# A change to a kernel

A Trainium2 kernel in raw Bass. Each change is traced through the code before it is run; then its result is given, and at the end why.

## The inputs

From the reference program:

~~~python
D_MODEL = 1024
BATCH = 1
SEQ = 512
DEPTH = 1
N_MEM = 256
EPS = 1e-6
GLA_HEADS = 4
GLA_DK = D_MODEL // (2 * GLA_HEADS)
GLA_DV = D_MODEL // GLA_HEADS
GLA_RANK = 16
GLA_GATE_NORM = 16.0
GLA_CHUNK = 64
DSA_HEADS = 8
DSA_KV_HEADS = 2
DSA_HD = D_MODEL // DSA_HEADS
IDX_HEADS = 8
IDX_DIM = 64
TOPK_MAX = 256
Q_BLOCK = 128
REL_BUCKETS = 32
REL_MAX_DIST = 128
X_HEADS = 4
X_HD = D_MODEL // X_HEADS
N_BRANCH = 3
SPLIT_SIZES = (
    GLA_HEADS * GLA_DK,
    GLA_HEADS * GLA_DK,
    GLA_HEADS * GLA_DV,
    GLA_RANK,
    GLA_HEADS * GLA_DV,
    DSA_HEADS * DSA_HD,
    DSA_KV_HEADS * DSA_HD,
    DSA_KV_HEADS * DSA_HD,
    IDX_HEADS * IDX_DIM,
    IDX_DIM,
    IDX_HEADS,
    DSA_HEADS * DSA_HD,
    X_HEADS * X_HD,
    X_HEADS * X_HD,
    N_BRANCH * D_MODEL,
)
W_IN_COLS = 11352
DEPTH_2 = 2
N_A_LAYERS = DEPTH_2 // 2
N_B_LAYERS = DEPTH_2 - N_A_LAYERS
HEAD_DIM = 64
ROPE_THETA = 10000.0
MLSTM_HEADS = 4
MLSTM_DQK = MLSTM_DV // 2
MLSTM_CHUNK = 64
def setup_inputs(seed=0):
    out = dict(first_inputs(seed))
    for name, value in second_inputs(seed + 1).items():
        if name != "x":
            out[name + "_2"] = value
    return out
def setup_inputs(seed=0):
    import zlib
    import numpy as np
    out = dict(_drawn_inputs(seed))
    spreads = {}
    factors = {'g_mem': 5.444,
     'g_mem_2': 3.64,
     'sinks_b_2': 27.334,
     'b_gla_a': 3.147,
     'g_gla': 2.872,
     'g_mlstm_out_2': 3.06,
     'g_kv_2': 8.0}
    for name, (base, spread) in spreads.items():
        noise = np.random.default_rng([zlib.crc32(name.encode()), seed]).standard_normal(out[name].shape)
        drawn = base * np.exp(spread * noise) if base else spread * noise
        out[name] = __import__('jax').numpy.asarray(drawn.astype(out[name].dtype))
    for name, factor in factors.items():
        out[name] = (out[name] * factor).astype(out[name].dtype)
    return out
~~~

## The kernel

This version passes the check below. Parts that the changes do not touch are left out, as marked.

~~~python
import math
from contextlib import ExitStack
import numpy as np
import concourse.bass as bass
from concourse import mybir
F32 = mybir.dt.float32
F32R = mybir.dt.float32r
I32 = mybir.dt.int32
U32 = mybir.dt.uint32
ALU = mybir.AluOpType
ACT = mybir.ActivationFunctionType
AX = mybir.AxisListType
P = 128
D = 1024
T = 512
NT = T // P
KT = D // P
C = 256
M = 256
EPS = 1e-6
NEG = -1e30
GLA_H, GLA_DK, GLA_DV, GLA_RANK, GLA_NORM = 4, 128, 256, 16, 16.0
# ... lines 23 to 26 left out
ML_H, ML_DK, ML_DV = 4, 96, 192
SOFTCAP = 15.0
SW_H, SW_KV, SW_HD = 12, 4, 64
MEM_H, MEM_HD = 4, 64
# ... lines 31 to 33 left out
TAKEN = -3.4e38
HIDDEN = -3.3e38
# ... lines 36 to 47 stand in the diff
LINE_HEAD = (LINE + 1) * P
TURN = (6.28125, 0.0019350051879882812, 3.0199159795074593e-07)
# ... lines 50 to 57 left out
def slots():
# ... lines 59 to 78 left out
    for c in range(4):
        full("w_in", O_GATES + D + C * c)
# ... lines 81 to 84 left out
    for c in range(4):
        full("w_in", O_GATES + 2 * D + C * c)
# ... lines 87 to 113 left out
class Waits:
    def __init__(self, eng, chain):
        self.eng, self.chain, self.at, self.links = eng, chain, {}, 0
    def next(self, sem, by=1):
        self.at[sem.name] = self.at.get(sem.name, 0) + by
        self.eng.wait_ge(sem, self.at[sem.name])
# ... lines 120 to 123 left out
def build(nc, stream, x_in, mem_in, mem2_in, consts, cols, gposts, wup, gmlb, pos_in, line, out):
    ctx = ExitStack()
    with ctx:
# ... lines 127 to 141 left out
        K = sb("K", [P, K_ALL])
        V = sb("V", [P, V_COLS])
# ... lines 144 to 151 left out
        xp2 = place("xp2", 0, [P, 3, NT, M])
        xpt2 = place("xpt2", 12, [P, 2, 2, T])
        mo = place("mo", 28, [P, 2, T])
        close()
        place, close = region("XR", 16)
        X = place("X", 0, [P, NT, D])
# ... lines 158 to 162 left out
        yhi = place("yhi", 0, [P, KT, T], F32R)
        ylo = place("ylo", 16, [P, KT, T], F32R)
        merged = place("merged", 32, [P, KT, T])
        dhi = place("dhi", 64, [P, KT, T], F32R)
        dlo = place("dlo", 80, [P, KT, T], F32R)
# ... lines 168 to 203 left out
        memx = place("memx", 64, [P, 2, D])
        memxa = place("memxa", 0, [P, 2, D])
        memj = place("memj", 72, [P, 2, D])
# ... lines 207 to 214 left out
        lv = place("lv", 48, [P, NT, ML_H, ML_DV + 1])
# ... lines 216 to 220 left out
        at = place("at", 8, [P, NT, T])
        hm = place("hm", 16, [P, NT, ML_H, ML_DV])
        yahi = place("yahi", 32, [P, KT, T], F32R)
        yalo = place("yalo", 0, [P, KT, T], F32R)
        ljunk = place("ljunk", 94, [P, ML_DV])
# ... lines 226 to 236 left out
        so = place("so", 62, [P, 6, T])
# ... lines 238 to 247 left out
        PS = ctx.enter_context(nc.psum_tensor("PS", [P, 8, 512], F32))
        def col(tensor, a, n=1):
            return tensor[:, a:a + n]
        ident = K[:, K_ID:K_ID + P]
        u64 = K[:, K_U64:K_U64 + P]
        u128 = K[:, K_U128:K_U128 + P]
        ones = K[:, K_ONE:K_ONE + P]
        swa = K[:, K_SWA:K_SWA + C]
        dcm = K[:, K_DCM:K_DCM + P]
        lcm = K[:, K_LCM:K_LCM + P]
# ... lines 258 to 264 stand in the diff
        iwt = small[:, 48:80].rearrange("p (t h) -> p t h", t=NT)
# ... lines 266 to 284 left out
        def score_bank(s):
            bank, at_ = ((4, 0), (5, 0), (6, 0), (5, 384))[s]
            return PS[:, bank, at_:at_ + T - s * P]
        S = {}
# ... lines 289 to 292 left out
        hi_ready = [sem(f"hi_ready{p}") for p in range(2)]
# ... lines 294 to 300 stand in the diff
                gk_ready gkt_ready kt_turned kt_copied att_psum att_ready gla_upd S_ready
# ... lines 302 to 307 left out
                lsc_psum lw_arg lw_exp at_ready num_psum hm_ready hm_sq hm_root hm_done hm_turned
                mem_first rope_arg rope_sin rope_done rope_turned rot_copied ffn_silu ffn_a ffn_hi ffn_lo
                ffo_free ones_ready pos_loaded x_again""".split():
# ... lines 311 to 313 left out
        def _(pe):
# ... lines 315 to 325 left out
            def gemm_features(hi, lo, groups=(0, P), tokens=T, arrival=None):
# ... lines 327 to 329 left out
                for g, c in enumerate(groups):
                    for k in range(KT):
                        if arrival and g == 0:
                            arrival(k)
                        last = three(PS[:, 2 * (m % 2) + g, 0:tokens], k, KT,
                                     (whi[:, p, k, c:c + P], wlo[:, p, k, c:c + P]), (hi[:, k, :], lo[:, k, :]))
                last.then_inc(slot_used[p], 1)
                n, m = n + 1, m + 1
            def gemm_tokens(hi, lo, width=C, tiles=NT, arrival=None):
                nonlocal n, m
                slot_begin()
                p = n % 2
                for t in range(tiles):
                    out_ = PS[:, 2 * (m % 2) + t // 2, (t % 2) * C:(t % 2) * C + width]
                    for k in range(KT):
                        if arrival and t == 0:
                            arrival(k)
                        last = three(out_, k, KT, (hi[:, k, t * P:t * P + P], lo[:, k, t * P:t * P + P]),
                                     (whi[:, p, k, 0:width], wlo[:, p, k, 0:width]))
                last.then_inc(slot_used[p], 1)
                n, m = n + 1, m + 1
# ... lines 351 to 368 left out
            def attention(units, logits, turn, values):
                for u in range(-2, units + 1):
                    if u + 2 < units:
                        if u >= 0:
                            w.next(S["p_exp"])
                        logits(u + 2, 2 * (u % 2)).then_inc(S["lg_psum"], 1)
                    if 0 <= u < units:
                        w.next(S["p_norm"])
                        if u:
                            w.next(S["pt_ready"])
                        turn(u).then_inc(S["p_turned"], 1)
                    if u >= 1:
                        if u == units:
                            w.next(S["pt_ready"])
                        if u >= 2:
                            w.next(S["o_copied"])
                        values(u - 1).then_inc(S["pv_psum"], 1)
                w.next(S["p_exp"], 2)
                w.next(S["o_copied"])
            def memory_attention(heads, parts, values_, cross):
                p_, pt_ = (xp, xpt) if cross else (xp2, xpt2)
                def logits(h, b):
                    ps_ = parts(h)
                    for t in range(NT):
                        for i, (q_, k_, (rows, kt)) in enumerate(ps_):
                            last = nc.tensor.matmul(PS[:, b + t // 2, (t % 2) * C:(t % 2) * C + M],
                                                    q_[rows, kt, t * P:t * P + P], k_[rows, kt, :],
                                                    start=(i == 0), stop=(i == len(ps_) - 1))
                    return last
                def turn(h):
                    for j in range(2):
                        for t in range(NT):
                            last = nc.tensor.transpose(PS[:, 4 + j, t * P:t * P + P], p_[:, h % 3, t, j * P:j * P + P], ident)
                    return last
                def values(h):
                    for v in range(2 if cross else 1):
                        for j in range(2):
                            if cross:
                                last = nc.tensor.matmul(PS[:, 6 + v, :], values_[:, j, h * X_HD + v * P:h * X_HD + v * P + P],
                                                        pt_[:, h % 2, j, :], start=(j == 0), stop=(j == 1))
                            else:
                                r = MEM_HD * (h % 2)
                                last = nc.tensor.matmul(PS[r:r + MEM_HD, 6, :], values_[:, j, h * MEM_HD:h * MEM_HD + MEM_HD],
                                                        pt_[:, h % 2, j, :], start=(j == 0), stop=(j == 1))
                    return last
                attention(heads, logits, turn, values)
# ... lines 415 to 421 left out
            def merge():
                for c in range(4):
                    gemm_features(hhi, hlo)
# ... lines 425 to 435 stand in the diff
            for c in range(4):
# ... lines 437 to 442 left out
            for c in range(4):
                gemm_tokens(hhi, hlo)
# ... lines 445 to 448 left out
            pe.wait_ge(S["gate_w_loaded"], 32)
# ... lines 450 to 519 left out
            gemm_tokens(hhi, hlo)
            stored()
            def logits(u, b):
                qt, heads = u // 4, 2 * (u % 4)
                for i in range(2):
                    last = nc.tensor.matmul(PS[:, b + i, 0:(qt + 1) * P], dq[:, heads + i, qt * P:qt * P + P],
                                            dk[:, heads // 4, 0:(qt + 1) * P], start=True, stop=True)
# ... lines 527 to 539 left out
            attention(4 * NT, logits, turn, values)
# ... lines 541 to 543 left out
            turn_normed(memx, S["memn_ready"])
            for c in range(4):
                gemm_features(mhi, mlo, tokens=M, arrival=None if c else normed)
            for c in range(4):
                gemm_tokens(mhi, mlo, tiles=2)
# ... lines 549 to 551 left out
            memory_attention(X_H, lambda h: [(xq, mk, (slice(0, P), 2 * h + i)) for i in range(2)], mv, True)
# ... lines 553 to 563 stand in the diff
                h0 = w.at[S["hlo_ready"].name]
                w.at[S["hlo_ready"].name] += 4
# ... lines 566 to 604 left out
            gemm_features(hhi, hlo, groups=(0,), arrival=normed)
# ... lines 606 to 662 left out
            def turn_rotated(i):
                w.next(S["rope_done"])
                for j in range(2):
# ... lines 666 to 668 left out
                    for t in range(NT):
                        src = (sqr[:, i - 1] if i else skr)[:, t, j * P:j * P + P]
                        last = nc.tensor.transpose(PS[:, 4 + b % 4, t * P:t * P + P], src, ident)
# ... lines 672 to 674 left out
            gemm_tokens(bhi, blo)
            for c in range(1, 3):
                gemm_tokens(bhi, blo)
# ... lines 678 to 682 left out
            gemm_features(mhi, mlo, tokens=M, arrival=normed)
            gemm_tokens(mhi, mlo, tiles=2)
# ... lines 685 to 699 left out
            def values(h):
# ... lines 701 to 705 left out
                                                spt[:, h % 2, 2 * t + b - 1, :], start=(b == (0 if t else 1)), stop=(b == 1))
# ... lines 707 to 715 stand in the diff
        def _(act):
            w = Waits(act, S["act_chain"])
            n = m = 0
            def copy(out_, in_, scale=1.0, func=ACT.Copy):
                return nc.scalar.activation(out_, in_, func, scale=scale)
            def split(s):
                if s < NS:
                    act.wait_ge(raw_ready[s % 2], 16 * (s // 2 + 1))
                    if s >= 2:
                        act.wait_ge(slot_used[s % 2], s // 2)
                    copy(whi[:, s % 2], raw[:, s % 2]).then_inc(hi_ready[s % 2], 1)
# ... lines 727 to 730 left out
            def taken(instruction):
                nonlocal n, m
                instruction.then_inc(pair_free[m % 2], 1)
                split(n + 2)
# ... lines 735 to 737 left out
            def store_features(dst, c, scale=1.0, tokens=T):
                computed()
                taken(copy(dst[:, 2 * c:2 * c + 2, :], pair()[:, :, 0:tokens], scale))
            def store_tokens(dst, c, scale=1.0, tiles=NT, func=ACT.Copy):
                computed()
                taken(copy(dst[:, :, c * C:(c + 1) * C], pair_tokens()[:, 0:tiles, :], scale, func))
            def passed(splits=True):
                nonlocal n, m
                if splits:
                    split(n + 2)
                n, m = n + 1, m + 1
            def row_roots(src, junk, tiles, out_, arrival, signal):
# ... lines 750 to 760 stand in the diff
                for k in ks:
# ... lines 762 to 768 stand in the diff
                for t in range(NT):
                    last = nc.scalar.activation(junk[:, t, :], banks[:, t, :], ACT.Square, accum_out=part[:, t, c:c + 1])
                last.then_inc(S["o_sq"], 1)
# ... lines 772 to 778 stand in the diff
                for c in range(4):
                    computed()
# ... lines 781 to 789 stand in the diff
            def z_products(o):
# ... lines 791 to 794 left out
            def output_upper(o, c):
                w.next(S["z_prod"])
                copy(yhi[:, 2 * c:2 * c + 2, :], o[:, 2 * c:2 * c + 2, :]).then_inc(S["y_hi"], 1)
            def merge(last=False):
                for c in range(4):
# ... lines 800 to 803 left out
                    passed()
# ... lines 805 to 811 stand in the diff
                        turned(u).then_inc(S["pt_ready"], 1)
                    if u + 2 < units:
                        w.next(S["lg_ready"])
                        exps(u + 2).then_inc(S["p_exp"], 1)
# ... lines 816 to 823 stand in the diff
                        last = nc.scalar.activation(p_[:, h % 3, t, :],
                                                    PS[:, 2 * (h % 2) + t // 2, (t % 2) * C:(t % 2) * C + C], ACT.Exp,
                                                    bias=nmax[:, h % 2, t:t + 1], accum_out=psum_[:, h % 2, t:t + 1])
                    return last
                def output(h):
                    if cross:
# ... lines 830 to 836 stand in the diff
                        w.next(S["relu_used"])
# ... lines 838 to 844 stand in the diff
            split(1)
# ... lines 846 to 865 left out
            nc.scalar.activation(lscr[:, :, :], lscr[:, :, :], ACT.Ln, bias=1.0).then_inc(S["la_exp"], 1)
# ... lines 867 to 884 left out
                copy(go[:, 4:8, t * P:t * P + P], PS[:, 7, :].rearrange("p (v t) -> p v t", v=4)).then_inc(S["go_copied"], 1)
# ... lines 886 to 892 stand in the diff
                output_upper(go, c)
# ... lines 894 to 898 left out
            def exps(u):
                L = (u // 4 + 1) * P
                for i in range(2):
                    last = nc.scalar.activation(lg[:, u % 3, i, 0:L], lg[:, u % 3, i, 0:L], ACT.Exp,
                                                bias=nmax[:, u % 2, i:i + 1], accum_out=psum_[:, u % 2, i:i + 1])
                return last
            def turned(u):
                blocks = u // 4 + 1
                return copy(pt[:, u % 2, :, 0:blocks, :], PS[:, 4:6, 0:blocks * P].rearrange("p i (b q) -> p i b q", q=P))
            def output(u):
                qt, heads = u // 4, 2 * (u % 4)
# ... lines 910 to 917 stand in the diff
            for c in range(4):
# ... lines 919 to 921 left out
            memory_attention(X_H, True, xo)
# ... lines 923 to 925 left out
            def feed_forward(gain):
# ... lines 927 to 932 stand in the diff
                r0 = w.at.get(S["ffn_a"].name, 0)
# ... lines 934 to 943 left out
                w.at[S["ffn_a"].name] = r0 + FFT // 2
                n, m = n + FFT, m + FFT
                root_table()
                for c in range(4):
                    for r in range(0, FFT, KT):
# ... lines 949 to 951 left out
                        if r + KT < FFT or c < 3:
                            split(n + 2)
                        n += 1
# ... lines 955 to 960 stand in the diff
            for c in range(4):
                computed()
                dst = (lq if c < 2 else lk)[0:ML_DK, 2 * (c % 2):2 * (c % 2) + 2, :]
                taken(copy(dst, pair()[0:ML_DK], 1.0 if c < 2 else ML_DK ** -0.5))
                if c == 1:
# ... lines 966 to 970 left out
                    nc.scalar.activation(lex[:, :, :], lex[:, :, :], ACT.Ln, bias=1.0).then_inc(S["la_exp"], 1)
            w.next(S["lb_psum"])
            copy(Lb[:, :, :], PS[:, 4:8, :]).then_inc(S["lb_ready"], 1)
            for h in range(ML_H):
                computed()
                taken(copy(lv[:, :, h, 0:ML_DV], pair_tokens()[:, :, 0:ML_DV]))
                w.next(S["lw_arg"])
                for s in range(NT):
                    for j in range(s, NT):
                        js = slice(j * P, j * P + P)
                        src, bias = (at[:, s, js], 0.0) if j == s else (Lb[:, h, js], bi[:, s, j, h:h + 1])
                        last = nc.scalar.activation(at[:, s, js], src, ACT.Exp, bias=bias)
# ... lines 983 to 987 left out
                w.next(S["hm_ready"])
# ... lines 989 to 995 stand in the diff
            memory_attention(MEM_H, False, mo)
# ... lines 997 to 1003 stand in the diff
            for ks in (range(4), range(4, KT)):
                split_before = w.at[S["norm_turned"].name] + ks[0]
                upper(V_KV, hhi, ks)
# ... lines 1007 to 1012 stand in the diff
            def store_rotated(i):
# ... lines 1014 to 1021 left out
            memory_roots(memxb, memjb, 3)
# ... lines 1023 to 1030 left out
            def exps(h):
                for t in range(NT):
                    nc.scalar.activation(slg[:, h % 3, t, :], slg[:, h % 3, t, :], ACT.Exp, bias=nmax[:, h % 2, t:t + 1],
                                         accum_out=psum_[:, h % 2, t:t + 1])
                return nc.scalar.activation(esink[:, h % 2, :], nmax[:, h % 2, :], ACT.Exp, bias=V[:, V_SINK + h:V_SINK + h + 1])
            def output(h):
                r = slice(SW_HD * (h % 2), SW_HD * (h % 2) + SW_HD)
# ... lines 1038 to 1046 stand in the diff
        def _(dve):
            w = Waits(dve, S["dve_chain"])
            V_ = nc.vector
            n = m = 0
            def split(s):
                if s < NS:
                    dve.wait_ge(hi_ready[s % 2], s // 2 + 1)
                    V_.tensor_tensor(wlo[:, s % 2], raw[:, s % 2], whi[:, s % 2], ALU.subtract).then_inc(lo_ready[s % 2], 1)
            def pair():
                return PS[:, 2 * (m % 2):2 * (m % 2) + 2, :]
            def passed(count=1):
                nonlocal n, m
                for _ in range(count):
                    split(n + 2)
# ... lines 1061 to 1064 left out
            def norm_rows(t, src, dst, at_, roots, signal):
                w.next(roots)
                w.link(V_.reciprocal(rstd[:, at_ + t:at_ + t + 1], root[:, at_ + t:at_ + t + 1]))
                V_.tensor_scalar(dst[:, t], src[:, t], rstd[:, at_ + t:at_ + t + 1], None, ALU.mult).then_inc(signal, 1)
            def norm_memory(memory):
                for t in range(2):
                    norm_rows(t, memory, memory, 8, S["mem_root"], S["memn_ready"])
            def lower(gain, hi, lo, ks=range(KT)):
                for k in ks:
                    w.next(S["hhi_ready"])
                    V_.scalar_tensor_tensor(lo[:, k, :], PS[:, k, 0:hi.shape[2]], V[:, gain + k:gain + k + 1],
                                            hi[:, k, :], ALU.mult, ALU.subtract).then_inc(S["hlo_ready"], 1)
            def take_output(o, c, banks, free):
                w.next(S["o_sq"])
                if c == 3:
                    V_.tensor_reduce(ss[:, 0:NT], part[:, :, :], AX.X, ALU.add).then_inc(S["o_sum"], 1)
                V_.tensor_tensor(o[:, :, c * C:(c + 1) * C], banks,
                                 gpost[:, c * C:(c + 1) * C].unsqueeze(1).broadcast_to([P, NT, C]), ALU.mult).then_inc(free, 1)
            def mixed(loads):
                nonlocal n, m
                dve.wait_ge(S["gpost_loaded"], 16 * loads)
# ... lines 1086 to 1091 left out
            def residual(o, more=True):
                w.next(S["o_root"])
                w.link(V_.reciprocal(rstd[:, 0:NT], root[:, 0:NT]))
                for t in range(NT):
                    V_.scalar_tensor_tensor(X[:, t], o[:, t], rstd[:, t:t + 1], X[:, t], ALU.mult, ALU.add).then_inc(S["x_new"], 1)
                    if more and t:
# ... lines 1098 to 1113 stand in the diff
                    dve.wait_ge(pair_free[m % 2], m // 2 + 1)
                    V_.tensor_tensor(oc, oc, ztmp[:, :, :], ALU.mult).then_inc(S["z_prod"], 1)
                    passed()
                    output_lower(o, c)
            def merge(branch):
                nonlocal n, m
                for c in range(4):
# ... lines 1121 to 1136 left out
                    if branch == 2:
                        w.next(S["y_hi"])
                        V_.tensor_tensor(dlo[:, 2 * c:2 * c + 2, :], mc, dhi[:, 2 * c:2 * c + 2, :], ALU.subtract)\
# ... lines 1140 to 1146 stand in the diff
                    if u < units:
                        w.next(S["lg_psum"])
                        peaks(u).then_inc(S["lg_ready"], 1)
                    if u:
                        b = (u - 1) % 2
                        w.next(S["p_exp"])
                        sums, r = psum_[:, b, 0:count], prec[:, b, 0:count]
                        if sink:
                            w.link(V_.tensor_tensor(r, sums, esink[:, b, :], ALU.add))
                            sums = r
                        w.link(V_.reciprocal(r, sums))
# ... lines 1158 to 1168 stand in the diff
                    w.next(S["relu_ready"])
                    r_, iw = relu[:, h % 4, 0:(qt + 1) * P], iwt[:, qt, h:h + 1]
# ... lines 1171 to 1176 left out
            def take(qt, rounds, first=False, last=False):
                if first:
                    w.next(S["score_masked"])
                for r in range(rounds):
                    w.link(V_.max(top8, seen(qt)))
# ... lines 1182 to 1188 stand in the diff
            lower(V_PRE, hhi, hlo)
            split(1)
# ... lines 1191 to 1195 left out
            V_.tensor_scalar(nsink, V[:, V_SINK:V_SINK + SW_H], -1.0, None, ALU.mult)
# ... lines 1197 to 1212 left out
            V_.scalar_tensor_tensor(la[:, :, :], PS[:, 4:8, :], 0.0, lscr[:, :, :], ALU.min, ALU.subtract)\
                .then_inc(S["la_ready"], 1)
            passed()
            for h in range(GLA_H):
# ... lines 1217 to 1219 left out
                V_.tensor_tensor(ge[:, 2, :].rearrange("p (c t) -> p c t", t=64), blast.unsqueeze(2).broadcast_to([P, 8, 64]), b_,
                                 ALU.subtract).then_inc(S["ediff_ready"], 1)
# ... lines 1222 to 1245 left out
            V_.reciprocal(rstd16, root[:, 0:16]).then_inc(S["gla_rstd"], 1)
            def z_gain(c):
                for v in range(2):
                    V_.scalar_tensor_tensor(go[:, 2 * c + v, :], go[:, 2 * c + v, :], V[:, V_GLA + v:V_GLA + v + 1],
# ... lines 1250 to 1262 left out
            for c in range(4):
                output_lower(go, c)
# ... lines 1265 to 1268 left out
            def peaks(u):
                qt, heads = u // 4, 2 * (u % 4)
# ... lines 1271 to 1275 left out
                w.link(V_.tensor_tensor(l_[:, :, L - near:L], l_[:, :, L - near:L], tbias[:, heads:heads + 2, C - near:C], ALU.add))
                return V_.tensor_reduce(nmax[:, u % 2, 0:2], l_, AX.X, ALU.max, negate=True)
# ... lines 1278 to 1285 stand in the diff
            w.next(S["o_copied"], X_H)
            z_products(xo)
            merge(2)
            mixed(1)
# ... lines 1290 to 1295 stand in the diff
                r0 = w.at.get(S["ffn_hi"].name, 0)
                with dve.Fori(0, FFT // 2) as i:
                    dve.wait_ge(hi_ready[sg], i + (kg + 2))
                    V_.tensor_tensor(wlo[:, sg], raw[:, sg], whi[:, sg], ALU.subtract).then_inc(lo_ready[sg], 1)
# ... lines 1300 to 1305 left out
                    V_.tensor_tensor(alo[:, bass.ds(i * 2, 2), :], fa[:, :, :], ahi[:, bass.ds(i * 2, 2), :], ALU.subtract)\
                        .then_inc(S["ffn_lo"], 1)
                    dve.wait_ge(hi_ready[su], i + (ku + 2))
                    V_.tensor_tensor(wlo[:, su], raw[:, su], whi[:, su], ALU.subtract).then_inc(lo_ready[su], 1)
                w.at[S["ffn_hi"].name] = r0 + FFT // 2
                n, m = n + FFT, m + FFT
                dve.wait_ge(S["gpost_loaded"], 16 * loads)
                for c in range(4):
                    for r in range(0, FFT, KT):
                        if r + KT >= FFT:
                            take_output(o_ffn, c, PS[:, 4 * ((c + 1) % 2):4 * ((c + 1) % 2) + 4, 0:C], S["ffo_free"])
                        if r + KT < FFT or c < 3:
                            split(n + 2)
                        n += 1
                w.next(S["ffo_free"], 4)
                residual(o_ffn, more)
# ... lines 1322 to 1327 stand in the diff
            w.next(S["gt_turned"])
            V_.tensor_tensor(lgt, PS[:, 4, 0:32].rearrange("p (t g) -> p t g", t=NT),
                             V[:, V_BG:V_BG + 8].unsqueeze(1).broadcast_to([P, NT, 8]), ALU.add).then_inc(S["gate_soft"], 1)
# ... lines 1331 to 1333 left out
            V_.scalar_tensor_tensor(lgf, lgt[:, :, 4:8], 0.0, lex, ALU.min, ALU.subtract).then_inc(S["logf_ready"], 1)
            passed()
            w.next(S["cl_psum"])
            for t in range(NT):
                last = V_.tensor_tensor(bi[:, t, t, :], lgt[:, t, 0:4], PS[:, 4, 4 * t:4 * t + 4], ALU.subtract)
# ... lines 1339 to 1345 left out
            for h in range(ML_H):
                for s in range(NT):
                    ssl = slice(s * P, s * P + P)
                    last = V_.scalar_tensor_tensor(at[:, s, ssl], Lb[:, h, ssl], bi[:, s, s, h:h + 1], lcm, ALU.add, ALU.add)
# ... lines 1350 to 1353 left out
                for s in range(NT):
                    last = V_.tensor_tensor(at[:, s, s * P:T], at[:, s, s * P:T], score_bank(s), ALU.mult)
                last.then_inc(S["at_ready"], 1)
                if h == 3:
                    dve.wait_ge(S["gml_loaded"], 16)
# ... lines 1359 to 1364 left out
                w.link(V_.tensor_copy(lden.unsqueeze(2), num[:, :, ML_DV:ML_DV + 1]))
# ... lines 1366 to 1368 left out
                V_.tensor_tensor(hm[:, :, h, :], num[:, :, 0:ML_DV], lden.unsqueeze(2).broadcast_to([P, NT, ML_DV]), ALU.mult)\
                    .then_inc(S["hm_ready"], 1)
            lower(V_MEM0, mhi, mlo)
            w.next(S["hm_root"])
            w.link(V_.reciprocal(rstd16, root[:, 0:16]))
            for t in range(NT):
                for h in range(ML_H):
                    last = V_.scalar_tensor_tensor(hm[:, t, h, :], hm[:, t, h, :], rstd16[:, 4 * t + h:4 * t + h + 1],
                                                   lo[:, t, h * ML_DV:(h + 1) * ML_DV], ALU.mult, ALU.mult)
                last.then_inc(S["hm_done"], 1)
            passed(2)
            memory_attention(MEM_H, xp2)
# ... lines 1381 to 1393 stand in the diff
            w.link(V_.tensor_copy(posf, posi))
# ... lines 1395 to 1406 left out
            def rotate(src, dst):
                stored()
                w4 = "p t (h a d) -> p t h a d"
                x, y, xc, xs = (b_.rearrange(w4, a=2, d=32) for b_ in (src, dst, ra, rb))
                cos = cs[:, 0].unsqueeze(2).broadcast_to([P, NT, 8, 32])
                sin = cs[:, 1].unsqueeze(2).broadcast_to([P, NT, 4, 32])
                V_.tensor_tensor(ra[:, :, :].rearrange("p t (h d) -> p t h d", d=32), src.rearrange("p t (h d) -> p t h d", d=32),
# ... lines 1414 to 1416 left out
                V_.tensor_tensor(y[:, :, :, 0, :], xc[:, :, :, 0, :], xs[:, :, :, 0, :], ALU.subtract)
# ... lines 1418 to 1425 left out
            norm_memory(memxb)
# ... lines 1427 to 1429 left out
            def peaks(h):
# ... lines 1431 to 1433 left out
                w.link(V_.tensor_tensor(slg[:, h % 3, 1:NT], ps_[:, 1:NT, :], swa.unsqueeze(1).broadcast_to([P, NT - 1, C]), ALU.add))
# ... lines 1435 to 1443 stand in the diff
        @block.gpsimd
        def _(pool):
            w = Waits(pool, S["pool_chain"])
            def gain(i):
                if i:
                    pool.wait_ge(S["x_new"], NT * i)
                pool.dma_start(gpost[:, :], gposts[i:i + 1, :].broadcast_to([P, D])).then_inc(S["gpost_loaded"], 16)
# ... lines 1451 to 1463 left out
            pool.dma_start(X[:, :, :], x_in.rearrange("(t p) d -> p t d", p=P)).then_inc(S["x_again"], 16)
            pool.dma_start(memx[:, :, :], mem_in.rearrange("(t p) d -> p t d", p=P)).then_inc(S["mem_loaded"], 16)
            gain(1)
            pool.dma_start(memxa[:, :, :], mem2_in.rearrange("(t p) d -> p t d", p=P)).then_inc(S["mem_loaded"], 16)
            pool.dma_start(gmb[:, :], gmlb.broadcast_to([P, 768])).then_inc(S["gml_loaded"], 16)
# ... lines 1469 to 1474 left out
        def _(sp):
# ... lines 1476 to 1485 stand in the diff
            with sp.Fori(1, NS // 2) as i:
                for p in range(2):
                    sp.wait_ge(lo_ready[p], i)
                    sp.dma_start(raw[:, p], stream[bass.ds(i, 1), p]).then_inc(raw_ready[p], 16)
            for t in range(NT):
                sp.wait_ge(S["x_new"], NT * 4 + t + 1)
                sp.dma_start(out[t * P:t * P + P, :], X[:, t, :]).then_inc(S["out_stored"], 16)
            sp.wait_ge(S["out_stored"], 16 * NT)
# ... lines 1494 to 1498 left out
def constants():
    a, b = np.arange(P)[:, None], np.arange(P)[None, :]
    k = np.zeros((P, K_ALL), np.float32)
    k[:, K_ID:K_ID + P] = a == b
    k[:, K_U64:K_U64 + P] = (a <= b) & (a // 64 == b // 64)
    k[:, K_U128:K_U128 + P] = a <= b
    k[:, K_ONE:K_ONE + P] = 1.0
    d = a + P - np.arange(C)[None, :]
    k[:, K_SWA:K_SWA + C] = np.where((d >= 0) & (d < P), 0.0, NEG)
    k[:, K_DCM:K_DCM + P] = np.where(b <= a, 0.0, NEG)
    k[:, K_LCM:K_LCM + P] = np.where(b >= a, 0.0, NEG)
    for i in range(384):
# ... lines 1511 to 1517 stand in the diff
    from concourse.bass_utils import run_bass_kernel_spmd
# ... lines 1519 to 1530 left out
    cols = np.zeros((P, V_COLS), np.float32)
    for at, v in ((V_PRE, a["g_pre"][0]), (V_MEM, a["g_mem"][0]), (V_GLA, a["g_gla"][0]),
                  (V_MIX0, a["g_mix_pre_2"][0]), (V_FFN0, a["g_ffn_pre_2"][0]), (V_KV, a["g_kv_2"]),
                  (V_MIX1, a["g_mix_pre_2"][1]), (V_FFN1, a["g_ffn_pre_2"][1]),
                  (V_MEM0, a["g_mem_2"][0]), (V_MEM1, a["g_mem_2"][1])):
        cols[:, at:at + v.size // P] = v.reshape(-1, P).T
# ... lines 1537 to 1542 stand in the diff
        "consts": constants(), "cols": cols,
        "gposts": np.stack([a["g_post"][0], a["g_mix_post_2"][0], a["g_ffn_post_2"][0],
# ... lines 1545 to 1554 left out
    out = nc.dram_tensor("out", (T, D), F32, kind="ExternalOutput").ap()
    build(nc, t["stream"], t["x"], t["mem"], t["mem2"], t["consts"], t["cols"], t["gposts"], t["wup"], t["gml"],
          t["positions"], line, out)
    r = run_bass_kernel_spmd(nc, [{f"in_{name}": v for name, v in arrays.items()}], core_ids=[0])
    return r.results[0]["out"].reshape(1, T, D)
~~~

## The check

Each version is built for the chip and then run in the instruction-level simulator with its race detector on. The run must end, and the outputs must be finite and agree with the reference within bounds. A version can fail by a data race, a semaphore race, a deadlock, NaN or inf, wrong values, a read of memory that it has not written, or a refusal by the build. The simulator fills memory that was never written with NaN and refuses most reads of bytes that still belong to an earlier tile. The race detector takes semaphore waits and drains, with what follows from them, as order. Queue order serves between TensorE's matmuls and transposes, except in the row-tile case below; on another engine it does not order a compute instruction's write after an earlier compute instruction's read, whatever the distance. It also counts as data races, when nothing orders them, two engines on one PSUM bank and 32-partition quadrant, reads included; two matmuls from different row tiles of one tiling mode into one bank and quadrant; and two Pool instructions in which different Q7 cores both read or both write the same 16 partitions, the cores being counted from each operand's start partition. A wait on an engine's compute instruction covers its earlier compute instructions. Most reads of SBUF or PSUM bytes last written under another tensor's name are refused, padding included.

## Change 1, to the kernel above

~~~diff
--- before.py
+++ after.py
@@ -36,12 +36,12 @@
 O_GQ, O_GK, O_GV, O_GA, O_GZ = 0, 512, 1024, 2048, 2064
 O_DQ, O_DK, O_DV, O_IQ, O_IK, O_IW, O_DZ = 3088, 4112, 4368, 4624, 5136, 5200, 5208
 O_XQ, O_XZ, O_GATES = 6232, 7256, 8280
-K_ID, K_U64, K_U128, K_ONE, K_SWA, K_DCM, K_LCM, K_HOT, K_INV, K_EPS = (
-    0, 128, 256, 384, 512, 768, 896, 1024, 1408, 1440)
-K_ALL = 1441
+K_ID, K_U64, K_U128, K_ONE, K_SWA, K_DCM, K_LCM, K_HOT, K_INV = (
+    0, 128, 256, 384, 512, 768, 896, 1024, 1408)
+K_ALL = 1440
 V_PRE, V_MEM, V_GLA, V_MIX0, V_FFN0, V_KV, V_MIX1, V_FFN1, V_MEM0, V_MEM1 = (
     0, 8, 16, 18, 26, 34, 42, 50, 58, 66)
-V_RB31, V_BG, V_SINK = 74, 82, 90
+V_EPS, V_BG, V_SINK = 74, 82, 90
 V_ALL = 102
 V_COLS = V_ALL + DSA_H
 LINE = 512
@@ -258,7 +258,7 @@
         hot = K[0:BUCKETS, K_HOT:K_HOT + 384]
         inv = K[:, K_INV:K_INV + 32]
         relb_v = V[0:BUCKETS, V_ALL:V_COLS]
-        epsc = K[:, K_EPS:K_EPS + 1]
+        epsv = V[:, V_EPS:V_EPS + 1]
         ss = small[:, 0:16]
         root = small[:, 16:32]
         rstd = small[:, 32:48]
@@ -294,7 +294,7 @@
         lo_ready = [sem(f"lo_ready{p}") for p in range(2)]
         slot_used = [sem(f"slot_used{p}") for p in range(2)]
         pair_free = [sem(f"pair_free{p}") for p in range(2)]
-        for name in """x_loaded0 x_loaded1 x_loaded2 x_loaded3 const_loaded gate_w_loaded gpost_loaded gpost_used gml_loaded
+        for name in """x_loaded0 x_loaded1 x_loaded2 x_loaded3 vectors_loaded ident_loaded tables_loaded gate_w_loaded gpost_loaded gpost_used gml_loaded
                 out_stored norm_root xn_ready mem_root memn_ready norm_turned hhi_ready hlo_ready act_chain dve_chain
                 pool_chain z_gain z_prod y_hi y_lo g_sig merged_hi merged_ready
                 special_ready iw_turned la_abs la_psum la_exp la_ready b_psum eb_ready ediff_ready ekt_ready
@@ -425,11 +425,12 @@
                     if c == 0:
                         w.next(S["y_lo"], 4)
                     gemm_features(yhi, ylo)
-            pe.wait_ge(S["const_loaded"], 32)
+            pe.wait_ge(S["ident_loaded"], 16)
             turn_normed(xn, S["xn_ready"])
             gemm_features(hhi, hlo, arrival=normed)
             for c in range(2):
                 gemm_features(hhi, hlo)
+            pe.wait_ge(S["tables_loaded"], 16)
             for t in range(NT):
                 nc.tensor.transpose(PS[:, 4, t * 32:t * 32 + 32], spT[0:32, t * P:t * P + P], ident[0:32, 0:32])
             nc.tensor.matmul(PS[0:DSA_H, 5, 0:384], relb_v, hot, start=True, stop=True).then_inc(S["iw_turned"], 1)
@@ -553,11 +554,11 @@
             for c in range(4):
                 gemm_features(hhi, hlo)
             merge()
-            def merged_split(k):
+            def pair_split(k):
                 if k % 2 == 0:
                     w.next(S["y_lo"])
             for c in range(4):
-                gemm_tokens(dhi, dlo, arrival=None if c else merged_split)
+                gemm_tokens(dhi, dlo, arrival=None if c else pair_split)
             def feed_forward():
                 nonlocal n, m
                 turn_normed(xn, S["xn_ready"])
@@ -707,9 +708,8 @@
                 return last
             attention(SW_H, logits, turn, values)
             memory_attention(MEM_H, memory_parts(mqb), mv2, False)
-            w.next(S["y_lo"], 4)
-            for c in range(4):
-                gemm_tokens(yhi, ylo)
+            for c in range(4):
+                gemm_tokens(yhi, ylo, arrival=None if c else pair_split)
             feed_forward()
             assert n == NS
         @block.scalar
@@ -750,11 +750,10 @@
                 for t in range(tiles):
                     arrival(t)
                     w.link(nc.scalar.activation(junk[:, t], src[:, t], ACT.Square, accum_out=ss[:, out_ + t:out_ + t + 1]))
-                    nc.scalar.activation(root[:, out_ + t:out_ + t + 1], ss[:, out_ + t:out_ + t + 1], ACT.Sqrt, bias=epsc,
+                    nc.scalar.activation(root[:, out_ + t:out_ + t + 1], ss[:, out_ + t:out_ + t + 1], ACT.Sqrt, bias=epsv,
                                          scale=1.0 / D).then_inc(S[signal], 1)
             def new_roots(o):
                 row_roots(X, o, NT, 4, lambda t: w.next(S["x_new"]), "norm_root")
-                split(n + 1)
             def memory_roots(src, junk, loads):
                 row_roots(src, junk, 2, 8, lambda t: act.wait_ge(S["mem_loaded"], 16 * loads), "mem_root")
             def upper(gain, hi, ks=range(KT)):
@@ -762,7 +761,7 @@
                     w.next(S["norm_turned"])
                     copy(hi[:, k, :], PS[:, k, 0:hi.shape[2]], V[:, gain + k:gain + k + 1]).then_inc(S["hhi_ready"], 1)
             def root_table():
-                nc.scalar.activation(root[:, 12:13], epsc, ACT.Sqrt)
+                nc.scalar.activation(root[:, 12:13], epsv, ACT.Sqrt)
             def o_squares(c, banks, junk):
                 if c:
                     w.next(S["o_sq"])
@@ -772,7 +771,7 @@
             def o_roots():
                 w.next(S["o_sq"])
                 w.next(S["o_sum"])
-                nc.scalar.activation(root[:, 0:NT], ss[:, 0:NT], ACT.Sqrt, bias=epsc, scale=1.0 / D)\
+                nc.scalar.activation(root[:, 0:NT], ss[:, 0:NT], ACT.Sqrt, bias=epsv, scale=1.0 / D)\
                     .then_inc(S["o_root"], 1)
             def mixed(junk):
                 root_table()
@@ -781,9 +780,8 @@
                     o_squares(c, pair_tokens(), junk)
                     passed(splits=c < 3)
                 o_roots()
-            def split_output(src, count, at=0, hi=yhi):
-                for c in range(count):
-                    copy(hi[:, at + 2 * c:at + 2 * c + 2, :], src[:, 2 * c:2 * c + 2, :]).then_inc(S["y_hi"], 1)
+            def output_part(src, c, dst):
+                copy(dst, src[:, 2 * c:2 * c + 2, :]).then_inc(S["y_hi"], 1)
             def z_gate(c):
                 computed()
                 taken(copy(zbuf[:, 2 * c:2 * c + 2, :], pair(), func=ACT.Silu))
@@ -805,7 +803,7 @@
                     if last:
                         w.next(S["merged_ready"])
                         copy(dhi[:, 2 * c:2 * c + 2, :], merged[:, 2 * c:2 * c + 2, :]).then_inc(S["y_hi"], 1)
-            def attention(units, exps, turned, output):
+            def attention(units, exps, turned, output, beside=None):
                 for u in range(-2, units + 1):
                     if 0 <= u < units:
                         w.next(S["p_turned"])
@@ -816,8 +814,10 @@
                     if u >= 1:
                         w.next(S["pv_psum"])
                         output(u - 1).then_inc(S["o_copied"], 1)
+                    if beside and 0 <= u < 3:
+                        beside(u)
                 w.next(S["o_copied"], units)
-            def memory_attention(heads, cross, dst):
+            def memory_attention(heads, cross, dst, beside=None):
                 p_, pt_ = (xp, xpt) if cross else (xp2, xpt2)
                 def exps(h):
                     for t in range(NT):
@@ -830,7 +830,7 @@
                         return copy(dst[:, 2 * h:2 * h + 2, :], PS[:, 6:8, :])
                     r = slice(MEM_HD * (h % 2), MEM_HD * (h % 2) + MEM_HD)
                     return copy(dst[r, h // 2, :], PS[r, 6, :])
-                attention(heads, exps, lambda h: copy(pt_[:, h % 2], PS[:, 4:6, :]), output)
+                attention(heads, exps, lambda h: copy(pt_[:, h % 2], PS[:, 4:6, :]), output, beside)
             def index_relu(qt, half):
                 for h in range(4 * half, 4 * half + 4):
                     if qt > 1 or half:
@@ -838,7 +838,7 @@
                     w.next(S["idx_psum"])
                     copy(relu[:, h % 4, 0:(qt + 1) * P], PS[:, 4 + h % 4, 0:(qt + 1) * P], func=ACT.Relu)\
                         .then_inc(S["relu_ready"], 1)
-            act.wait_ge(S["const_loaded"], 32)
+            act.wait_ge(S["vectors_loaded"], 16)
             row_roots(X, o_mix, NT, 4, lambda t: act.wait_ge(S[f"x_loaded{t}"], 16), "norm_root")
             split(0)
             upper(V_PRE, hhi)
@@ -886,7 +886,7 @@
             w.next(S["go_copied"], NT)
             copy(gsq[:, :, :], go[:, :, :], func=ACT.Square).then_inc(S["sq_ready"], 1)
             w.next(S["ssq_psum"])
-            nc.scalar.activation(root[:, 0:16], PS[:, 4, 0:16], ACT.Sqrt, bias=epsc, scale=1.0 / GLA_DV)\
+            nc.scalar.activation(root[:, 0:16], PS[:, 4, 0:16], ACT.Sqrt, bias=epsv, scale=1.0 / GLA_DV)\
                 .then_inc(S["gla_root"], 1)
             z_gate(3)
             for c in range(4):
@@ -910,8 +910,8 @@
                 return copy(do[:, heads:heads + 2, qt * P:(qt + 1) * P], PS[:, 6, 0:2 * P].rearrange("p (i q) -> p i q", i=2))
             attention(4 * NT, exps, turned, output)
             z_products(do)
+            memory_roots(memx, memj, 1)
             merge()
-            memory_roots(memx, memj, 1)
             upper(V_MEM, mhi)
             for c in range(4):
                 store_features(mk, c, tokens=M)
@@ -927,6 +927,7 @@
                 nonlocal n, m
                 new_roots(o_mix)
                 upper(gain, hhi)
+                split(n + 1)
                 sg, su = n % 2, (n + 1) % 2
                 kg, ku = n // 2, (n + 1) // 2
                 pg = m % 2
@@ -955,6 +956,7 @@
                 o_roots()
             new_roots(o_mix)
             upper(V_MIX0, hhi)
+            split(n + 1)
             memory_roots(memxa, memj, 2)
             computed()
             taken(copy(gT[0:8, :], pair()[0:8, 0, :]))
@@ -989,7 +991,7 @@
                 for t in range(NT):
                     w.link(nc.scalar.activation(ljunk[:, :], hm[:, t, h, :], ACT.Square,
                                                 accum_out=ss[:, 4 * t + h:4 * t + h + 1]))
-            nc.scalar.activation(root[:, 0:16], ss[:, 0:16], ACT.Sqrt, bias=epsc, scale=1.0 / ML_DV).then_inc(S["hm_root"], 1)
+            nc.scalar.activation(root[:, 0:16], ss[:, 0:16], ACT.Sqrt, bias=epsv, scale=1.0 / ML_DV).then_inc(S["hm_root"], 1)
             upper(V_MEM0, mhi)
             store_features(mk2, 0, tokens=M)
             store_tokens(mv2, 0, tiles=2)
@@ -997,7 +999,7 @@
             for k in range(6):
                 w.next(S["hm_turned"])
                 copy(yahi[:, k, :], PS[:, 4 + k % 4, :]).then_inc(S["y_hi"], 1)
-            split_output(mo, 1, at=6, hi=yahi)
+            output_part(mo, 0, yahi[:, 6:8, :])
             mixed(junk2)
             feed_forward(V_FFN0)
             new_roots(o_ffn)
@@ -1007,6 +1009,7 @@
                 for i, k in enumerate(ks):
                     act.wait_ge(S["hlo_ready"], split_before + i + 1)
                     copy(bhi[:, k, :], PS[:, k, :], V[:, V_MIX1 + k:V_MIX1 + k + 1]).then_inc(S["hhi_ready"], 1)
+            split(n + 1)
             for j in range(2):
                 w.next(S["rope_arg"])
                 copy(cs[:, j], cs[:, j], func=ACT.Sin).then_inc(S["rope_sin"], 1)
@@ -1038,9 +1041,8 @@
                 return copy(so[r, h // 2, :], PS[r, 6, :])
             attention(SW_H, exps, lambda h: copy(spt[:, h % 2], PS[:, 4:6, :].rearrange("p b (j q) -> p (b j) q", q=P)[:, 0:7, :]),
                       output)
-            memory_attention(MEM_H, False, mo)
-            split_output(so, 3)
-            split_output(mo, 1, at=6)
+            memory_attention(MEM_H, False, mo, lambda c: output_part(so, c, yhi[:, 2 * c:2 * c + 2, :]))
+            output_part(mo, 0, yhi[:, 6:8, :])
             mixed(junk2)
             feed_forward(V_FFN1)
         @block.vector
@@ -1098,16 +1100,11 @@
                         norm_rows(t - 1, X, xn, 4, S["norm_root"], S["xn_ready"])
                 if more:
                     norm_rows(NT - 1, X, xn, 4, S["norm_root"], S["xn_ready"])
-                    split(n + 1)
-            def split_output(src, count, at_=0, hi=yhi, lo_=ylo):
-                for c in range(count):
-                    w.next(S["y_hi"])
-                    V_.tensor_tensor(lo_[:, at_ + 2 * c:at_ + 2 * c + 2, :], src[:, 2 * c:2 * c + 2, :],
-                                     hi[:, at_ + 2 * c:at_ + 2 * c + 2, :], ALU.subtract).then_inc(S["y_lo"], 1)
+            def output_part(src, c, hi, lo_):
+                w.next(S["y_hi"])
+                V_.tensor_tensor(lo_, src[:, 2 * c:2 * c + 2, :], hi, ALU.subtract).then_inc(S["y_lo"], 1)
             def output_lower(o, c):
-                w.next(S["y_hi"])
-                V_.tensor_tensor(ylo[:, 2 * c:2 * c + 2, :], o[:, 2 * c:2 * c + 2, :], yhi[:, 2 * c:2 * c + 2, :], ALU.subtract)\
-                    .then_inc(S["y_lo"], 1)
+                output_part(o, c, yhi[:, 2 * c:2 * c + 2, :], ylo[:, 2 * c:2 * c + 2, :])
             def z_products(o):
                 for c in range(4):
                     oc = o[:, 2 * c:2 * c + 2, :]
@@ -1140,7 +1137,7 @@
                             .then_inc(S["y_lo"], 1)
                     if not branch:
                         take(3, 4, last=(c == 3))
-            def attention(units, p, count, peaks, sink=False):
+            def attention(units, p, count, peaks, sink=False, beside=None):
                 for u in range(units + 1):
                     if u >= 3:
                         w.next(S["p_turned"])
@@ -1158,11 +1155,13 @@
                         pu = p(u - 1)
                         V_.tensor_tensor(pu, pu, r.unsqueeze(2).broadcast_to([P, count, pu.shape[2]]), ALU.mult)\
                             .then_inc(S["p_norm"], 1)
+                        if beside and u <= 3:
+                            beside(u - 1)
                 w.next(S["p_turned"], 2)
-            def memory_attention(heads, p_):
+            def memory_attention(heads, p_, beside=None):
                 attention(heads, lambda h: p_[:, h % 3], NT,
                           lambda h: V_.tensor_reduce(nmax[:, h % 2, :], PS[:, 2 * (h % 2):2 * (h % 2) + 2, :]
-                                                     .rearrange("p b (u c) -> p (b u) c", u=2), AX.X, ALU.max, negate=True))
+                                                     .rearrange("p b (u c) -> p (b u) c", u=2), AX.X, ALU.max, negate=True), beside=beside)
             def index_sum(qt, half):
                 score = seen(qt)
                 for h in range(4 * half, 4 * half + 4):
@@ -1182,7 +1181,6 @@
                     w.link(V_.match_replace(seen(qt), top8, seen(qt), TAKEN))
                 if last:
                     w.link(V_.tensor_scalar(seen(qt), seen(qt), TAKEN, NEG, ALU.not_equal, ALU.mult))
-            dve.wait_ge(S["const_loaded"], 32)
             for t in range(NT):
                 norm_rows(t, X, xn, 4, S["norm_root"], S["xn_ready"])
             split(0)
@@ -1278,8 +1276,8 @@
             attention(4 * NT, lambda u: lg[:, u % 3, :, 0:(u // 4 + 1) * P], 2, peaks)
             w.next(S["o_copied"], 4 * NT)
             z_products(do)
+            norm_memory(memx)
             merge(1)
-            norm_memory(memx)
             lower(V_MEM, mhi, mlo)
             passed(12)
             memory_attention(X_H, xp)
@@ -1290,6 +1288,7 @@
             def feed_forward(gain, loads, more=True):
                 nonlocal n, m
                 lower(gain, hhi, hlo)
+                split(n + 1)
                 sg, su = n % 2, (n + 1) % 2
                 kg, ku = n // 2, (n + 1) // 2
                 pg, pu, mg = m % 2, (m + 1) % 2, m // 2
@@ -1322,6 +1321,7 @@
             dve.wait_ge(S["x_again"], 16)
             residual(o_mix)
             lower(V_MIX0, hhi, hlo)
+            split(n + 1)
             norm_memory(memxa)
             V_.memset(lv[:, :, :, ML_DV:ML_DV + 1], 1.0).then_inc(S["ones_ready"], 1)
             passed(3)
@@ -1381,13 +1381,14 @@
             for k in range(6):
                 w.next(S["y_hi"])
                 V_.tensor_tensor(yalo[:, k, :], PS[:, 4 + k % 4, :], yahi[:, k, :], ALU.subtract).then_inc(S["y_lo"], 1)
-            split_output(mo, 1, at_=6, hi=yahi, lo_=yalo)
+            output_part(mo, 0, yahi[:, 6:8, :], yalo[:, 6:8, :])
             mixed(2)
             residual(o_mix)
             feed_forward(V_FFN0, 3)
             for ks in (range(4), range(4, KT)):
                 lower(V_KV, hhi, hlo, ks)
                 lower(V_MIX1, bhi, blo, ks)
+            split(n + 1)
             ang, arg, ki, kf = (b_[:, 0, i:i + 128].rearrange("p (t d) -> p t d", t=NT)
                                 for b_, i in ((ra, 0), (ra, 128), (rb.bitcast(I32), 0), (rb, 128)))
             dve.wait_ge(S["pos_loaded"], 16)
@@ -1435,9 +1436,8 @@
                 w.link(V_.tensor_reduce(nmax[:, b, :], slg[:, h % 3], AX.X, ALU.max, negate=True))
                 return V_.tensor_scalar(nmax[:, b, :], nmax[:, b, :], nsink[:, h:h + 1], None, ALU.min)
             attention(SW_H, lambda h: slg[:, h % 3], NT, peaks, sink=True)
-            memory_attention(MEM_H, xp2)
-            split_output(so, 3)
-            split_output(mo, 1, at_=6)
+            memory_attention(MEM_H, xp2, lambda c: output_lower(so, c))
+            output_part(mo, 0, yhi[:, 6:8, :], ylo[:, 6:8, :])
             mixed(4)
             residual(o_mix)
             feed_forward(V_FFN1, 5, more=False)
@@ -1476,10 +1476,11 @@
             for t in range(NT):
                 sp.dma_start(X[:, t, :], x_in[t * P:t * P + P, :]).then_inc(S[f"x_loaded{t}"], 16)
                 if t == 0:
-                    sp.dma_start(K[:, :], consts).then_inc(S["const_loaded"], 16)
-                    sp.dma_start(V[:, :], cols).then_inc(S["const_loaded"], 16)
+                    sp.dma_start(V[:, :], cols).then_inc(S["vectors_loaded"], 16)
+                    sp.dma_start(K[:, 0:P], consts[:, 0:P]).then_inc(S["ident_loaded"], 16)
             for p in range(2):
                 sp.dma_start(raw[:, p], stream[0, p]).then_inc(raw_ready[p], 16)
+            sp.dma_start(K[:, P:K_ALL], consts[:, P:K_ALL]).then_inc(S["tables_loaded"], 16)
             sp.dma_start(wup_s[:, :], wup[0:GLA_RANK, :]).then_inc(S["gate_w_loaded"], 16)
             sp.dma_start(ba_s[:, :], wup[GLA_RANK:GLA_RANK + 1, :]).then_inc(S["gate_w_loaded"], 16)
             sp.dma_start(posi, pos_in).then_inc(S["pos_loaded"], 16)
@@ -1511,7 +1512,6 @@
         k[t5_bucket(255 - i), K_HOT + i] += 1.0
         k[BUCKETS - 1, K_HOT + i] -= 1.0
     k[:, K_INV:K_INV + 32] = np.float32(1.0) / np.float32(10000.0) ** (np.arange(0, 64, 2, dtype=np.float32) / np.float32(64))
-    k[:, K_EPS] = EPS
     return k
 def kernel(**inputs):
     import concourse.bacc as bacc
@@ -1537,6 +1537,7 @@
     cols[:, V_BG:V_BG + 8] = a["b_gates_a_2"][0]
     cols[:, V_SINK:V_SINK + SW_H] = a["sinks_b_2"][0]
     cols[0:BUCKETS, V_ALL:V_COLS] = a["rel_bias"]
+    cols[:, V_EPS] = EPS
     arrays = {
         "stream": stream.reshape(NS // 2, 2, P, KT * C),
         "x": a["x"][0], "mem": a["mem"][0], "mem2": a["mem_2"][0],
~~~

### Trace

1. The hunks in diff order.
 - Constants: `K_EPS` goes, `V_EPS` takes column 74 of V, and `K_ALL` becomes 1440.
 - Views: `epsc` becomes `epsv`.
 - Semaphores: `const_loaded` becomes `vectors_loaded`, `ident_loaded`, `tables_loaded`.
 - PE: waits `ident_loaded` first and `tables_loaded` after three gemms. `merged_split` is renamed `pair_split`. The last mixing gemms take it as `arrival` in place of `w.next(S["y_lo"], 4)`.
 - ACT: the eps operand changes. `split(n + 1)` leaves `new_roots` and stands after `upper`. `split_output` becomes `output_part`. `attention` and `memory_attention` gain `beside`. `memory_roots(memx, memj, 1)` moves before `merge()`.
 - DVE: `split(n + 1)` leaves `residual` and stands after `lower`. `output_part` and `beside` are added. The `const_loaded` wait goes. `norm_memory(memx)` moves before `merge(1)`.
 - SP: V is loaded first, then K columns 0 to 127, and K columns 128 to 1439 after the two raw loads.
 - Host: the eps value moves from `constants()` to `cols`.

2. Columns. V_RB31 held 74 to 81 and `V_BG` starts at 82, so column 74 is free of the printed neighbours. No printed line still names V_RB31. `K_INV` 1408 plus 32 is 1440, exactly `K_ALL`. `cols[:, V_EPS] = EPS` fills all 128 rows, and the full-width V DMA carries them. `epsv` is a [128, 1] fp32 SBUF pointer operand, legal for an ACTIVATE bias.

3. Does any engine read V or K before its load? ACT waits `vectors_loaded` 16 before its first root. DVE's first V read follows `w.next(roots)` on `norm_root`, which ACT increments after that wait. Its `lower` gains are covered this way. PE's `ident` spans K columns 0:128 and is waited for. `relb_v` is V, reached through the norm and `hhi_ready` chain. `hot` is K 1024:1408, read after `tables_loaded`. DVE consumers of `swa` come long after `iw_turned`. Each of the three semaphores receives one DMA of 16, so full completion is what is awaited. This closes.

4. Splits. ACT now makes `split(n + 1)` after the upper part at V_MIX0, in both `feed_forward` calls' heads plus the first layer's, and after the bhi loop. DVE does the same after `lower` at the same sites. Each side removed the call from one helper and added it where that helper's users follow: o_mix then FFN, o_ffn then V_MIX0, o_mix then FFN0, o_ffn then KV, o_mix then FFN1. ACT waits `raw_ready` and `slot_used` as before, and PE's first following gemm uses slot n, split earlier. The orders match between engines.

5. The moved memory norm. `memx` lies at 64 to 72 KiB and `memj` at 72 to 80. `merged` is at 32 to 48 by the printed places, and `dhi` at 64 is written only with `last` or branch 2. Through these two, `merge(1)` therefore does not touch `memx`. The placement of `do` is in left-out lines, so overlap with `memj` cannot be settled there.

6. The new `beside` calls. Could the two engines' insertions wait on each other? ACT's `attention` in order for `MEM_H` = 4 units:
 - u = -2: `w.next(S["lg_ready"])` number 1, `exps(0)`, `p_exp` 1.
 - u = -1: `lg_ready` 2, `exps(1)`, `p_exp` 2.
 - u = 0: `p_turned` 1, `turned(0)` giving `pt_ready`. Then `if u + 2 < units` holds (2 < 4), so `w.next(S["lg_ready"])` number 3, then `exps(2)`. Only after that comes `beside(0)`, `output_part(so, 0, yhi[:, 0:2, :])`, which raises `y_hi`.

7. DVE's `attention` in order:
 - u = 0: `lg_psum` 1, `peaks(0)`, `lg_ready` 1. `if u:` is false.
 - u = 1: `lg_psum` 2, `peaks(1)`, `lg_ready` 2. Then `p_exp` 1, the reciprocal, the product with `p_norm` 1. Then `u <= 3`, so `beside(0)` runs `output_lower(so, 0)`, whose first act is `w.next(S["y_hi"])`.
 - u = 2: `peaks(2)` would give `lg_ready` 3.

8. The two lists joined (counts relative to the start of this call). DVE at u = 1 stands on the first new `y_hi`. ACT issues it after its third `lg_ready`, and that increment stands in DVE's u = 2, behind the wait. PE at u = 0 has `p_norm` 1 and gives `p_turned` 1, so ACT does get past `p_turned`, then stops at `lg_ready` 3. No other engine is printed raising `lg_ready`.

9. Could DVE's wait be met by a surplus of `y_hi`? `Waits.next` raises its target by one each time, so a surplus would need ACT increments that DVE never counted. Printed pairs match: four by `output_upper` against four `output_lower`, four in the last merge against branch 2, six plus one in the first memory part, three plus one here. A surplus would have let DVE read `yhi` early in the passing version, so none exists. Could ACT's third `lg_ready` be met early? Each unit of `attention` gives one and takes one, in every call. No spare remains.

10. The middle and last trips follow the same shape: ACT's `beside(1)` comes after `lg_ready` 4, which is DVE's u = 3, while DVE asks for it at u = 2. ACT's `beside(2)` has no such wait, since 2 + 2 < 4 is false. The first trip already stops both. The engines run their own in-order streams, as the Trainium skill's overview and debugging-hangs page describe semaphore waits, so neither stream can skip ahead.

11. PE's `pair_split` takes `y_lo` at k = 0, 2, 4, 6, four in all, as the old wait did. The pieces arrive in order c = 0, 1, 2, then the memory part. This would close, but is never reached.

12. Weighing: printed loads, splits and operands close, and placements in left-out lines (such as `do` against `memj`) are unseen. The cycle in steps 6 to 8 holds on every schedule: DVE waits `y_hi` for ACT, ACT waits `lg_ready` for DVE, in the last layer's memory attention. The forecast is a hang there.

Verdict before the run: it deadlocks (chance of passing: 3 in 100).

### Result

The version deadlocked.

~~~text
DeadlockException: Deadlock detected!
simulate(): machine quiescent with 23 timeline(s) still parked — deadlock:
  core 0 I-11758: parked on SemWait { wait: SyncWait { sync_type: semaphore, id: 176, ant_name: Some("lg_ready"), wait_mode: sem_ge_imm, wait_value: Some(39), wait_reg: None }, receive_overhead_ns: 8 }
  core 0 I-13618: parked on SemWait { wait: SyncWait { sync_type: semaphore, id: 134, ant_name: Some("y_hi"), wait_mode: sem_ge_imm, wait_value: Some(24), wait_reg: None }, receive_overhead_ns: 7 }
[cut]
~~~

## Trying a fix

Steps 6 to 8 found it. After 36 earlier units, `lg_ready` 39 is ACT's wait for unit 2; after 23 earlier increments, `y_hi` 24 is DVE's first `output_lower`. `beside(u - 1)` set it off: DVE must make its part one unit later. The message is cut.

~~~diff
--- before.py
+++ after.py
@@ -1156,6 +1156,6 @@
                         V_.tensor_tensor(pu, pu, r.unsqueeze(2).broadcast_to([P, count, pu.shape[2]]), ALU.mult)\
                             .then_inc(S["p_norm"], 1)
-                        if beside and u <= 3:
-                            beside(u - 1)
+                        if beside and 2 <= u <= 4:
+                            beside(u - 2)
                 w.next(S["p_turned"], 2)
             def memory_attention(heads, p_, beside=None):
~~~

DVE now asks for part c in trip c + 2, after `peaks(c + 2)` has raised the `lg_ready` that ACT needs before its part c. Part 2 falls in trip 4, where `peaks` is over, and the loop still makes three parts, so the counts hold. What remains is the unseen placement of `mqb` and its neighbours beside `yhi` and `ylo`, which are now written during the attention. The ordering gain outweighs that risk. Chance of passing: 82 in 100.

The patched version passed the check.

The patched version passed, which confirms that a later part on DVE ends the wait. It was not run on a chip. The patch cures the fault and keeps the change; each of DVE's three parts stands one trip later. "DVE must make its part one unit later" is too strong: ACT could instead make `beside(u)` right after `turned(u)`, ahead of its `lg_ready` wait. The placement of `mqb` was not settled by reading.

## Why change 1 failed

The deciding rule is that each engine takes its own stream in order, and a wait blocks all that stands behind it. Before the change `split_output` ran after the whole attention on both engines, so neither asked for the other's part inside the loop. A chip would hang too; the Trainium skill's page on debugging hangs lists unsatisfiable semaphore waits as a cause. Not run there.

The trace in hindsight. The forecast was right, and steps 6 to 8 decided it.

Step 4 is false in "o_mix then FFN, o_ffn then V_MIX0": the printed code has four sites, namely o_mix then V_MIX0, o_mix then FFN0, o_ffn then KV, and o_mix then FFN1. The same step's "plus the first layer's" is false too: `feed_forward` is called only for V_FFN0 and V_FFN1, and the first layer has none. Each of the four sites still gains one `split(n + 1)` per engine.

Step 9's "four by `output_upper` against four `output_lower`" is one round; there are three, for `go`, `do` and `xo`, so 12. The balance it argues from holds.

Step 10 is false in saying that the last trip follows the same shape. ACT's `beside(2)` has no `lg_ready` wait before it in its own trip, as the step itself says. DVE raises the `p_norm` that leads to `p_turned` 3 before it would ask for part 2, so that trip adds no cycle of its own.

Step 5 left `do` against `memj` open because the placement is left out. The deadlock does not settle that, but the patched version keeps the same move and passed the check.

To carry over. When paired work is inserted into the loops of two engines that already exchange semaphores, write out both in-order streams for every trip and check that the producer's inserted step stands ahead of any wait whose increment depends, directly or through another engine, on something that the consumer does only after its own inserted wait.
